# A change to a kernel

A Trainium2 kernel in raw Bass. Each change is traced through the code before it is run; then its result is given, and at the end why.

## The inputs

From the reference program:

~~~python
D_MODEL = 2048
BATCH = 1
SEQ = 512
DEPTH = 1
GRID_W = 64
CTX_LEN = 256
NORM_EPS = 1e-6
N_ADA = 6
D_LRU = D_MODEL // 2
LRU_HEADS = D_LRU // 128
LRU_BW = D_LRU // LRU_HEADS
CONV_W = 4
CONV_LEFT = 2
RGLRU_C = 8.0
D_POOL = D_MODEL // 4
POOL_WINDOWS = (2, 4, 8, 16)
N_POOL_GROUPS = len(POOL_WINDOWS)
POOL_GC = D_POOL // N_POOL_GROUPS
POOL_OUT_GC = D_MODEL // N_POOL_GROUPS
D_FOURIER = D_MODEL // 4
FOURIER_GROUPS = 4
FOURIER_GC = D_FOURIER // FOURIER_GROUPS
N_BRANCHES = 3
I_YA = D_LRU
I_XB = 2 * D_LRU
I_XC = I_XB + D_POOL
I_G = I_XC + D_FOURIER
D_IN = I_G + N_BRANCHES * D_MODEL
D_FF = ((8 * D_MODEL + 3 * 256 - 1) // (3 * 256)) * 256
kernel_name = "hybrid_gated_lru_pool_fourier_dit"
_drawn_inputs = setup_inputs
def setup_inputs(seed: int = 0) -> dict:
    key = jax.random.key(seed)
    ks = jax.random.split(key, 26)
    f32 = jnp.float32
    def nrm(k, shape, scale):
        return jax.random.normal(k, shape, f32) * scale
    a_init = jax.random.uniform(ks[15], (DEPTH, 2, D_LRU), f32, 0.9, 0.999) ** (1.0 / RGLRU_C)
    return {
        'x': nrm(ks[0], (BATCH, SEQ, D_MODEL), 1.0),
        'c': nrm(ks[1], (BATCH, D_MODEL), 1.0),
        'ctx': nrm(ks[2], (BATCH, CTX_LEN, D_MODEL), 1.0),
        'c_ctx': nrm(ks[3], (D_MODEL,), 1.0),
        'w_ada': nrm(ks[4], (DEPTH, D_MODEL, N_ADA * D_MODEL), 0.5 * D_MODEL ** -0.5),
        'b_ada': nrm(ks[5], (DEPTH, N_ADA * D_MODEL), 0.1),
        'norm1_g': 1.0 + nrm(ks[6], (DEPTH, D_MODEL), 0.05),
        'norm2_g': 1.0 + nrm(ks[7], (DEPTH, D_MODEL), 0.05),
        'w_in': nrm(ks[8], (DEPTH, D_MODEL, D_IN), D_MODEL ** -0.5),
        'conv_w': nrm(ks[9], (DEPTH, CONV_W, D_LRU), CONV_W ** -0.5),
        'conv_b': nrm(ks[10], (DEPTH, D_LRU), 0.02),
        'lru_wa': nrm(ks[11], (DEPTH, 2, LRU_HEADS, LRU_BW, LRU_BW), LRU_BW ** -0.5),
        'lru_ba': nrm(ks[12], (DEPTH, 2, LRU_HEADS, LRU_BW), 0.02),
        'lru_wx': nrm(ks[13], (DEPTH, 2, LRU_HEADS, LRU_BW, LRU_BW), LRU_BW ** -0.5),
        'lru_bx': nrm(ks[14], (DEPTH, 2, LRU_HEADS, LRU_BW), 0.02),
        'lru_lambda': jnp.log(a_init) - jnp.log1p(-a_init),
        'w_lru_out': nrm(ks[16], (DEPTH, D_LRU, D_MODEL), D_LRU ** -0.5),
        'w_pool': nrm(ks[17], (DEPTH, N_POOL_GROUPS, POOL_GC, POOL_OUT_GC), POOL_GC ** -0.5),
        'pool_scale': 1.0 + nrm(ks[18], (DEPTH, D_MODEL), 0.05),
        'w_fourier': nrm(ks[19], (DEPTH, D_FOURIER, D_MODEL), D_FOURIER ** -0.5),
        'b_gate': nrm(ks[20], (DEPTH, N_BRANCHES * D_MODEL), 0.02),
        'w_out': nrm(ks[21], (DEPTH, D_MODEL, D_MODEL), D_MODEL ** -0.5),
        'w_ffn_in': nrm(ks[22], (DEPTH, D_MODEL, 2 * D_FF), D_MODEL ** -0.5),
        'w_ffn_out': nrm(ks[23], (DEPTH, D_FF, D_MODEL), D_FF ** -0.5),
        'norm_f_g': 1.0 + nrm(ks[24], (D_MODEL,), 0.05),
    }
def setup_inputs(seed=0):
    import zlib
    import numpy as np
    out = dict(_drawn_inputs(seed))
    spreads = {}
    factors = {'norm2_g': 3.702, 'lru_ba': 55.615, 'lru_bx': 29.275, 'pool_scale': 7.342, 'b_gate': 8.0}
    for name, (base, spread) in spreads.items():
        noise = np.random.default_rng([zlib.crc32(name.encode()), seed]).standard_normal(out[name].shape)
        drawn = base * np.exp(spread * noise) if base else spread * noise
        out[name] = jnp.asarray(drawn.astype(out[name].dtype))
    for name, factor in factors.items():
        out[name] = (out[name] * factor).astype(out[name].dtype)
    return out
~~~

## The kernel

This version passes the check below. Parts that the changes do not touch are left out, as marked.

~~~python
from contextlib import ExitStack
import numpy as np
import concourse.bass as bass
from concourse import mybir
F32 = mybir.dt.float32
F32R = mybir.dt.float32r
ALU = mybir.AluOpType
ACT = mybir.ActivationFunctionType
ds = bass.ds
P = 128
D = 2048
T = 512
TC = 256
KT = D // P
# ... lines 15 to 26 left out
ADA_RING = 4
RANGES = ((0, 2), (2, 4), (6, 4), (10, 4), (14, 2))
PIECES = [(r, m) for r, (k0, nk) in enumerate(RANGES) for m in range(2 * nk)]
# ... lines 30 to 35 stand in the diff
TH = T // 2
ORDER = ("A11", "S2", "S1", "A22", "A12", "S3", "S4")
NG = NPAIR // 4
LAST = 3 * NG - 1
G_XA = 0
G_YX = G_XA + 16
G_MIX = G_YX + 32
G_OUT = G_MIX + 128
# ... lines 44 to 50 left out
C_BADA, C_N1, C_N2 = 0, 96, 112
C_BG, C_PS, C_CW, C_CB, C_NF = 128, 176, 192, 224, 232
C_BA, C_BX, C_LAM, C_C, C_CC = 248, 264, 280, 296, 312
NPRM = 328
PRM_ROWS = (128, 120, 80)
class Chain:
    def __init__(self, eng, sem):
        self.eng, self.sem, self.n, self.shift = eng, sem, 0, 0
    def link(self, ins):
        self.n += 1
        ins.then_inc(self.sem, 1)
        self.eng.wait_ge(self.sem, self.n + self.shift)
    def enter(self, i, start, per):
        self.at, self.per = self.n, per
# ... lines 65 to 68 left out
def build(nc, x, c, ctx_in, c_ctx, w_ada, b_ada, norm1_g, norm2_g, w_in, conv_w, conv_b, lru_wa, lru_ba,
          lru_wx, lru_bx, lru_lambda, w_lru_out, w_pool, pool_scale, w_fourier, b_gate, w_out,
          w_ffn_in, w_ffn_out, norm_f_g, consts, dft, out, x_fm):
    with ExitStack() as stack:
        kb = 1024
# ... lines 74 to 82 left out
        def sb(name, region, shape, dt=F32, off=0):
            return nc.alloc_sbuf_tensor_at(name, [P, *shape], dt, offset=where[region] + off)
# ... lines 85 to 153 left out
        four_lo = sb("four_lo", "yx", [4, T], F32R, 24 * kb)
        four_hi = sb("four_hi", "pf", [4, T], F32R)
        x_raw = sb("x_raw", "yx", [KT, T])
        x_tok = sb("x_tok", "u_hi", [4, D])
        ctx_tok = sb("ctx_tok", "hi", [2, D])
        squares = sb("squares", "pf", [D])
        xcs = sb("xcs", "pf", [2, 4, 256])
        sq = sb("sq", "pf", [2, T])
        sq_acc = sb("sq_acc", "pf", [2, T], F32, 4 * kb)
        diag2 = sb("diag2", "ada", [4, P], F32, 8 * kb)
        gate = sb("gate", "gate", [2, T])
# ... lines 165 to 174 stand in the diff
        ident, cs128, inv_cnt = const[:, 0:128], const[:, 128:384], const[:, 384:640]
        ones = misc("ones", [P])
        prm = misc("prm", [NPRM])
        cvec = misc("cvec", [KT, 2])
        mod1 = misc("mod1", [2, 2, KT])
        gsc1 = misc("gsc1", [2, KT])
        mod2 = misc("mod2", [64])
# ... lines 182 to 191 left out
        main = stack.enter_context(nc.psum_tensor("main", [P, 4, 512], F32))
        aux = stack.enter_context(nc.psum_tensor("aux", [P, 4, 512], F32))
        aux_flat = aux[:, :, :].rearrange("p b n -> p (b n)")
        def sem(name):
            return stack.enter_context(nc.semaphore(name))
# ... lines 197 to 203 left out
        ada2_landed = [sem(f"ada2_landed{s}") for s in range(2)]
# ... lines 205 to 207 left out
        hi_done, lo_done, unit_used = sem("hi_done"), sem("lo_done"), sem("unit_used")
# ... lines 209 to 213 left out
        root_done, diag_done, rstd_spread = sem("root_done"), sem("diag_done"), sem("rstd_spread")
# ... lines 215 to 219 left out
        tanh_done = sem("tanh_done")
# ... lines 221 to 227 left out
        ada2_used = [sem("ada2_used0"), sem("ada2_used1")]
        acc_used = sem("acc_used")
        m_hi, m_lo = sem("m_hi"), sem("m_lo")
# ... lines 231 to 268 left out
        ada_t = w_ada[0].rearrange("(c p) n -> p c n", p=P)
# ... lines 270 to 279 left out
        def _(sp):
            def unit(base, per, i, u, src, raw_only=False):
                if not (base == 0 and u < RING and isinstance(i, int) and i == 0):
                    sp.wait_ge(unit_used, base + u - RING + 1 + i * per)
                dst = w_raw[:, u % RING, 0, :] if raw_only else w_raw[:, u % RING, :, :]
                sp.dma_start(dst, src).then_inc(unit_landed[u % RING], 16)
            def ada_piece(n):
# ... lines 287 to 290 left out
                for t in range(2):
                    if nk == 4:
                        src, dst = ada_t[:, 2 * m:2 * m + 2, t * D + P * k0:t * D + P * k0 + 512], ada_pc[:, n % ADA_RING, :, t, :]
                    else:
                        src, dst = ada_t[:, 4 * m:4 * m + 4, t * D + P * k0:t * D + P * k0 + 256], ada_pq[:, n % ADA_RING, :, t, :]
                    sp.dma_start(dst, src).then_inc(ada_landed[n % ADA_RING], 16)
            def xa_unit(u):
                if u < 8:
                    q, j = u // 2, u % 2
                else:
                    q, j = u % 4, u // 4
                unit(0, 8, 0, u, in_t[:, UC * q:UC * q + UC, j * UN:j * UN + UN])
# ... lines 303 to 307 left out
            for n in range(32):
                ada_piece(n)
                if n in (1, 6, 22, 30):
# ... lines 311 to 328 stand in the diff
            window(7, 3, 1, G_YX + 28, 4, 0, 0)
            def mix(i):
                def gcols(branch):
                    return ds(i * UN + (I_G + branch * D), UN)
                u = 0
                for what in ("pool", "four", "lru"):
# ... lines 335 to 344 left out
                    elif what == "four":
                        src = four_t[:, :, ds(i // 2, 1), ds((i % 2) * UN, UN)]
                        unit(G_MIX, 16, i, u, src.rearrange("p c g n -> p c (g n)"))
                        u += 1
                    else:
                        for k in range(2):
                            src = lru_t[:, UC * k:UC * k + UC, ds(i // 2, 1), ds((i % 2) * UN, UN)]
# ... lines 352 to 354 left out
            with sp.Fori(1, 8) as i:
                mix(i)
            with sp.Fori(0, 4) as i:
                for j in range(2):
# ... lines 359 to 365 stand in the diff
            def up(base, per, i, b):
                for g in range(4):
                    col = (g % 2) * D_FF + (g // 2) * UN
                    for k in range(4):
                        src = ffi_t[:, UC * k:UC * k + UC, ds(b * (2 * UN) + col, UN)]
                        unit(base, per, i, 4 * g + k, src)
            def wino_load(p, c, b, v):
                k0 = 0 if v in ("A11", "S1", "S3") else HK
                col = (D_FF if v in ("S1", "S3", "A22") else 0) + 4 * P
                sp.dma_start(wf[b][v][:, :, :], ffi_t[:, k0:k0 + HK, ds(p * P + col, P)]).then_inc(raw_landed[b][v], 16)
            def hid_store(p, c, b):
                sp.wait_ge(hid_done, p + 1)
                sp.dma_start(hid_fm[:, ds(p + 4, 1), :].rearrange("p o n -> p (o n)"), hidb[:, b, :]).then_inc(hid_stored[b], 16)
# ... lines 379 to 395 left out
            for n, v in enumerate(("A11", "A12", "S3", "A22")):
                sp.wait_ge(unit_used, G_FF0 + 13 + n)
# ... lines 398 to 494 left out
        def _(act):
# ... lines 496 to 504 left out
            for r, first, src, n in rows:
                if len(src.shape) == 1:
                    src = src.rearrange("(a b) -> a b", b=P)
                elif len(src.shape) == 3:
                    src = src.rearrange("d h b -> (d h) b")
                else:
                    src = src.rearrange("d (a b) -> (d a) b", b=P)
# ... lines 512 to 547 left out
            def xa_out(i, j):
                act.wait_ge(unit_used, 7 + j if i == 0 else 8 + 4 * j + 4)
# ... lines 550 to 559 left out
            def decay(h, d):
# ... lines 561 to 563 left out
                act.activation(lb[:, d, :], aux_flat[:, 1280:2048], ACT.Tanh, bias=prm_h(C_BX, d, h), scale=0.5).then_inc(tanh_done, 1)
                act.wait_ge(tanh_done, h * 2 + d + 1)
                cc = c2[:, ds(hd, 1)]
                act.activation(lt[:, d, :], la[:, d, :], ACT.Tanh, bias=cc, scale=cc)
                act.activation(la[:, d, :], la[:, d, :], ACT.Exp, bias=cc, scale=cc).then_inc(decay_done, 1)
# ... lines 569 to 574 left out
            def gelu(h, p, copies):
                act.wait_ge(pair_free[p], copies)
                act.activation(yx[:, ds(h, 1), :], yx[:, ds(h, 1), :], ACT.Gelu_apprx_tanh).then_inc(gelu_done, 1)
            def product_hi(h):
                act.wait_ge(prod_done, h + 1)
                act.activation(act_r[:, ds(h, 1), 0, :], act_f[:, ds(h, 1), 1, :], ACT.Copy).then_inc(act_hi, 1)
# ... lines 581 to 586 stand in the diff
                        roots(h - 1)
                    if u == 2:
                        if not first:
                            act.wait_ge(lru_done, h)
                        decay(h, 0)
                    if u == 3:
                        if not first:
                            product_hi(h - 1)
                        decay(h, 1)
                act.wait_ge(unit_used, base + u0 + 4 + i * per)
                act.activation(yx[:, ds(h * 2, 2), :], main[:, 2 * p:2 * p + 2, :], ACT.Copy).then_inc(pair_free[p], 1)
            act.wait_ge(c2_ready, 1)
            act.wait_ge(x_stored, 16)
            window(0, 0, 0, G_YX, 4, 0, 0, first=True)
            with act.Fori(0, 3) as i:
                window(i * 2 + 1, i, 1, G_YX + 4, 8, i, 0)
                window(i * 2 + 2, i, 0, G_YX + 4, 8, i, 4)
# ... lines 604 to 618 stand in the diff
                act.wait_ge(unit_used, used)
                if k == 1:
# ... lines 621 to 629 left out
            def mix(i, u0=0, last=False):
                for u in range(u0, 16):
                    if u + 2 != POOL_AT:
# ... lines 633 to 642 stand in the diff
                    act.wait_ge(gate_used, 14)
                    act.wait_ge(unit_used, G_OUT - 2)
                    for k in range(14):
                        mixed_hi(k)
            roots(7)
# ... lines 648 to 655 stand in the diff
            branch_gate(0, 3, G_MIX + 4)
            chunk_out(0)
# ... lines 658 to 672 stand in the diff
            mix(7, 0, True)
            def out_steps(i, first=False, last=False):
                for u in range(8):
                    hi(G_OUT, 8, i, u + 2)
                    if first and u == 0:
# ... lines 678 to 683 stand in the diff
                        if not first:
                            act.wait_ge(sq_added, i * 2 + (j - 1))
                        dst = sq_acc if first and j == 0 else sq
                        rows = ds(i * 4 + 2 * j, 2)
# ... lines 688 to 701 left out
            act.activation(rmid[:, :], aux[:, 2, 0:4], ACT.Sqrt, bias=eps_t[:, :], scale=1.0 / D).then_inc(rms_ready, 1)
            for k in range(KT):
                act.wait_ge(v_aff, k + 1)
                act.activation(u_hi[:, k, :], v_f[:, k, :], ACT.Identity, bias=mod2[:, 16 + k:17 + k]).then_inc(v_hi, 1)
# ... lines 706 to 708 left out
            def silu_pair(pr, used):
                act.wait_ge(unit_used, G_FF0 + used)
# ... lines 711 to 845 left out
            for h in range(2):
# ... lines 847 to 858 left out
                for t in range(2):
                    src = main[:, 2 + t, :] if h == 0 else main[:, t, :]
# ... lines 861 to 863 left out
        def _(pe):
# ... lines 865 to 924 left out
            def xa_half(k, j):
# ... lines 926 to 931 left out
                if c == 3:
                    ins.then_inc(unit_used, 1)
# ... lines 934 to 939 stand in the diff
            turn_params()
# ... lines 941 to 982 left out
            early(3, *range(2, 8))
# ... lines 984 to 989 stand in the diff
                for k in range(4):
                    u = 8 + 4 * j + k
                    pe.wait_ge(lo_done, u + 1)
# ... lines 993 to 998 stand in the diff
                pe.wait_ge(conv_done, h + 1)
                if not isinstance(h, int) or h or d:
                    pe.wait_ge(tanh_done, h * 2 + d)
# ... lines 1002 to 1004 left out
                for ty in range(2):
                    w = gate_w[:, p, ty, d, :]
                    pe.matmul(aux[:, 2 * ty, TC:2 * TC], w, xcv[:, 0:TC], start=True, stop=True)
                    ins = pe.matmul(aux[:, 2 * ty + 1, :], w, xcv[:, TC:TCAT], start=True, stop=True)
                ins.then_inc(gates_done, 1)
            def window(h, hh, p, base, per, i, u0):
                pe.wait_ge(pair_free[p], hh + 2)
                for k in range(4):
# ... lines 1013 to 1018 stand in the diff
                window(i * 2 + 2, i + 1, 0, G_YX + 4, 8, i, 4)
            window(7, 3, 1, G_YX + 28, 4, 0, 0)
# ... lines 1021 to 1035 left out
            def fourier():
                pe.wait_ge(tanh_done, 16)
# ... lines 1038 to 1045 left out
            def mix(i, first=False):
                u = 0
                for j, what in enumerate(("g", "pool", "g", "four", "g", "lru")):
# ... lines 1049 to 1052 left out
                        pe.wait_ge(pair_free[p], i * 3 + (Q_MIX // 2 + j // 2))
                    if what == "g":
# ... lines 1055 to 1060 stand in the diff
                        landed(pe, G_MIX, 16, i, u)
                        pe.wait_ge(pool_done, 4)
                        for n in range(2):
                            ins = pe.matmul(main[:, 2 * p + n, :], w_raw[:, u % RING, 0, n * P:n * P + P],
                                            yx[:, ds(i // 2 + 8, 1), :].rearrange("p o n -> p (o n)"), start=True, stop=True)
                        ins.then_inc(unit_used, 1)
                        u += 1
                    elif what == "four":
                        pe.wait_ge(four_lo_done, 4)
                        unit(G_MIX, 16, i, u, p, lambda cc: (four_hi[:, cc, :], four_lo[:, cc, :]), True, True)
                        u += 1
                    else:
                        pe.wait_ge(act_lo, 8)
# ... lines 1074 to 1095 stand in the diff
                    pe.matmul(aux[:, 2, t:t + 1], sq_acc[:, n, t * P:t * P + P], ones[:, 0:1],
                              start=(n == 0 and t == 0), stop=False, skip_group_check=True)
# ... lines 1098 to 1104 left out
            pe.matmul(aux[:, 1, :], ones[:, :], diag2[:, :, :].rearrange("p t n -> p (t n)"), start=True, stop=True).then_inc(mid_spread, 1)
# ... lines 1106 to 1111 left out
            def up_first():
                for p in range(2):
                    pe.wait_ge(pair_free[p], Q_FF0 // 2)
                for k in range(3):
                    pe.wait_ge(lo_done, splits(G_FF0, 16, 0, 2 * k + 1))
                    for c in range(UC):
                        pe.wait_ge(v_lo, UC * k + c + 1)
                        for p in range(2):
                            for n in range(2):
                                kt = UC * k + c
                                ins = triple(main[:, 2 * p + n, :], (2 * k + p) % RING, c, n, u_hi[:, kt, :], u_lo[:, kt, :], kt == 0, False)
                            if c == UC - 1:
                                ins.then_inc(unit_used, 1)
                pe.wait_ge(v_lo, KT)
# ... lines 1126 to 1131 stand in the diff
                "A11": lambda k: (u_both[:, :, k, u_low], u_hi[:, k, u_low]),
                "A12": lambda k: (u_both[:, :, HK + k, u_low], u_hi[:, HK + k, u_low]),
# ... lines 1134 to 1229 left out
            last = splits_before(LAST)
# ... lines 1231 to 1282 left out
        def _(dve):
            chain = Chain(dve, dve_chain)
            link = chain.link
            def lo(base, per, i, u):
# ... lines 1287 to 1292 stand in the diff
            def raw_tile(i):
# ... lines 1294 to 1297 left out
                dve.wait_ge(root_done, i + 1)
                link(dve.reciprocal(rstd[:, i:i + 1], rstd[:, i:i + 1]))
                dve.tensor_scalar(diag[:, i, :], ident, rstd[:, i:i + 1], None, ALU.mult).then_inc(diag_done, 1)
# ... lines 1301 to 1303 left out
            dve.tensor_copy(prm[:, :], aux[:, 3, 0:NPRM]).then_inc(prm_ready, 1)
# ... lines 1305 to 1324 left out
            dve.tensor_scalar(c2[:, :], poly, 1e-20, -RGLRU_C / 2, ALU.max, ALU.mult).then_inc(c2_ready, 1)
# ... lines 1326 to 1330 left out
            def u_scale(k):
                dve.scalar_tensor_tensor(u_f[:, k, :], x_raw[:, k, :], gsc1[:, 0, k:k + 1], rstd_x[:, 0:T],
                                         ALU.mult, ALU.mult).then_inc(u_aff, 1)
                dve.scalar_tensor_tensor(ctx_f[:, k, :], ctx_f[:, k, :], gsc1[:, 1, k:k + 1], rstd_x[:, T:TCAT],
                                         ALU.mult, ALU.mult).then_inc(u_aff, 1)
            def u_low(k):
                for v, (f, l, h) in enumerate(((u_f, u_lo, u_hi), (ctx_f, ctx_lo, ctx_hi))):
                    dve.wait_ge(u_hi_done, 2 * k + v + 1)
                    dve.scalar_tensor_tensor(l[:, k, :], f[:, k, :], mod1[:, v, 0, k:k + 1], h[:, k, :].bitcast(F32),
                                             ALU.add, ALU.subtract).then_inc(u_lo_done, 1)
            for r, (k0, nk) in enumerate(RANGES):
# ... lines 1342 to 1360 left out
                if r in (0, 2, 3):
# ... lines 1362 to 1367 stand in the diff
            link(dve.memset(pad[:, :, PADX + T:PADX + T + 1], 0.0))
            def xa_out(i, j):
                dve.wait_ge(unit_used, 7 + j if i == 0 else 8 + 4 * j + 4)
                dve.tensor_copy(pad[:, 4 * i + 2 * j:4 * i + 2 * j + 2, 2:2 + TC],
# ... lines 1372 to 1381 stand in the diff
                row = ds(h, 1)
                def tap(k):
                    return prm[:, ds(h + (C_CW + 8 * k), 1)]
                if not isinstance(h, int) or h:
                    dve.wait_ge(gated, h * 2)
                for k in range(4):
                    for a, b, n in ((0, 0, TC), (TC, PADX - 2, T)):
                        src = pad[:, row, b + k:b + k + n].rearrange("p o n -> p (o n)")
# ... lines 1390 to 1397 left out
            def mid(h):
                for d in range(2):
# ... lines 1400 to 1402 left out
                    dve.scalar_tensor_tensor(lt[:, d, :], ld[:, :], 1.0, lt[:, d, :], ALU.add, ALU.mult).then_inc(q_done, 1)
            def gate_input(h):
                for d in range(2):
                    dve.wait_ge(tanh_done, h * 2 + d + 1)
                    dve.scalar_tensor_tensor(lb[:, d, :], lb[:, d, :], 1.0, xcv[:, :], ALU.add, ALU.mult).then_inc(gated, 1)
            def final(h):
# ... lines 1409 to 1420 left out
                dve.tensor_tensor(pad[:, ds(h, 1), 0:T].rearrange("p o n -> p (o n)"), lh[:, 0, :], lh[:, 1, :], ALU.add).then_inc(lru_done, 1)
            def product(h):
                dve.wait_ge(lru_done, h + 1)
                dve.wait_ge(gelu_done, h + 1)
                dve.tensor_tensor(act_f[:, ds(h, 1), 1, :], pad[:, ds(h, 1), 0:T], yx[:, ds(h, 1), :], ALU.mult).then_inc(prod_done, 1)
            def product_lo(h):
                dve.wait_ge(act_hi, h + 1)
                dve.tensor_tensor(act_r[:, ds(h, 1), 1, :], act_f[:, ds(h, 1), 1, :], act_r[:, ds(h, 1), 0, :].bitcast(F32), ALU.subtract).then_inc(act_lo, 1)
            def window(h, base, per, i, u0, first=False, last=False):
                for u in range(4):
                    lo(base, per, i, u0 + u + 2)
# ... lines 1432 to 1437 stand in the diff
                        gate_input(h)
                        if not last:
                            conv(h + 1)
                        if not first:
                            product_lo(h - 1)
# ... lines 1443 to 1448 stand in the diff
                chain.enter(i, 0, 22)
                window(i * 2 + 1, G_YX + 4, 8, i, 0)
                window(i * 2 + 2, G_YX + 4, 8, i, 4)
                chain.leave(3)
            window(7, G_YX + 28, 4, 0, 0, last=True)
            def pool_group(g):
# ... lines 1455 to 1460 left out
                src, dst, n = pw_a, pw_b, 80
                for k in range(g + 1):
                    n -= 1 << k
                    link(dve.tensor_tensor(dst[:, :, 0:n], src[:, :, 0:n], src[:, :, (1 << k):(1 << k) + n], ALU.add))
                    src, dst = dst, src
# ... lines 1466 to 1472 left out
            def four_out(g):
                cos, sin = aux[:, g, 1:NCOS - 1], aux[:, g, NCOS:T]
                dve.tensor_copy(four_f[:, g, 0:NCOS:NCOS - 1], aux[:, g, 0:NCOS:NCOS - 1])
                dve.tensor_copy(four_f[:, g, 1:NCOS - 1], sin)
# ... lines 1477 to 1493 stand in the diff
                dve.wait_ge(unit_used, i * 16 + (G_MIX + u + 1))
                dve.wait_ge(pair_free[0], i * 3 + (Q_MIX // 2 + k + 1))
                if k == 0:
                    for n in range(2):
                        ins = dve.scalar_tensor_tensor(mixed[:, ds(i * 2 + n, 1), :].rearrange("p o n -> p (o n)"),
# ... lines 1499 to 1501 left out
                else:
                    dve.tensor_tensor(gate[:, :, :], main[:, 2:4, :], gate[:, :, :], ALU.mult).then_inc(pair_free[1], 1)
# ... lines 1504 to 1506 left out
                    dve.tensor_tensor(dst, dst, gate[:, :, :], ALU.add).then_inc(gate_used, 1)
            def mixed_lo(k):
                dve.wait_ge(m_hi, k + 1)
                dve.tensor_tensor(u_lo[:, k, :], mixed[:, k, :], u_hi[:, k, :].bitcast(F32), ALU.subtract).then_inc(m_lo, 1)
            def mix(i, u0=0, last=False):
# ... lines 1512 to 1518 stand in the diff
                            mixed_lo(k)
                    if u in (4, 9, 15):
                        merge(i, u)
# ... lines 1522 to 1542 stand in the diff
            merge(0, 4)
# ... lines 1544 to 1557 stand in the diff
                return dve.scalar_tensor_tensor(mixed[:, ds(k, 1), :].rearrange("p o n -> p (o n)"), main[:, bank, :],
                                                mod2[:, ds(k, 1)], x_res[:, j, n, :], ALU.mult, ALU.add)
            def out_steps(i, first=False, last=False):
                for u in range(8):
                    lo(G_OUT, 8, i, u + 2)
                    j = u // 4
                    if first and u == 0:
# ... lines 1565 to 1571 stand in the diff
                        dve.wait_ge(sq_added, i * 2 + (j - 2))
                        dve.tensor_tensor(sq_acc[:, :, :], sq_acc[:, :, :], sq[:, :, :], ALU.add).then_inc(sq_added, 1)
                    if u % 4 == 3:
                        dve.wait_ge(res_landed[j], i * 16 + 16)
                        if last and j:
                            dve.wait_ge(half_done, 1)
                            residual(14, 2, 1, 0).then_inc(sq_first, 1)
                        dve.wait_ge(unit_used, i * 8 + (G_OUT + u + 1))
# ... lines 1580 to 1585 stand in the diff
            out_steps(3, last=True)
            dve.wait_ge(rms_ready, 1)
            link(dve.reciprocal(rmid[:, :], rmid[:, :]))
            for t in range(4):
                ins = dve.tensor_scalar(diag2[:, t, :], ident, rmid[:, t:t + 1], None, ALU.mult)
            ins.then_inc(mid_diag, 1)
            dve.wait_ge(mid_spread, 1)
            def v_scale(k):
                dve.scalar_tensor_tensor(v_f[:, k, :], mixed[:, k, :], gsc2[:, k:k + 1], aux[:, 1, :],
                                         ALU.mult, ALU.mult).then_inc(v_aff, 1)
            v_scale(0)
            for k in range(KT):
# ... lines 1598 to 1600 left out
                dve.scalar_tensor_tensor(u_lo[:, k, :], v_f[:, k, :], mod2[:, 16 + k:17 + k],
                                         u_hi[:, k, :].bitcast(F32), ALU.add, ALU.subtract).then_inc(v_lo, 1)
# ... lines 1603 to 1605 left out
            def token_sum(j):
# ... lines 1607 to 1611 left out
                for k in range(HK):
                    shift = dsh[:, k:k + 1] if j == 2 else mod2[:, 16 + HK + k:17 + HK + k]
                    src = v_f[:, HK + k, 0:TH] if j == 3 else v_f[:, HK + k, TH:T]
# ... lines 1615 to 1620 left out
            def hidden_pair(pr):
                dve.wait_ge(unit_used, G_FF0 + 8 * pr + 8)
                dve.wait_ge(pair_free[0], Q_FF0 // 2 + pr + 1)
                dve.tensor_tensor(hid0[:, pr, :, :], gate[:, :, :], main[:, 2:4, :], ALU.mult).then_inc(pair_free[1], 1)
# ... lines 1625 to 1658 left out
            def up_out(p, b):
                dve.wait_ge(product_done, p * 7 + 6)
                dve.scalar_tensor_tensor(ph, products(b, 1), -1.0, pa, ALU.mult, ALU.subtract).then_inc(h_done, 1)
# ... lines 1662 to 1664 left out
                dve.tensor_tensor(c21, products(b, 3), ph, ALU.add).then_inc(c21_done, 1)
# ... lines 1666 to 1668 left out
            def period(p, c, cn, b, first=False, last=False, extra=None):
# ... lines 1670 to 1681 left out
                dve.tensor_tensor(pg, products(b, 1), pa, ALU.add).then_inc(g_done, 1)
# ... lines 1683 to 1696 left out
            lo(G_FF0, 16, 0, 8)
            token_sum(2)
# ... lines 1699 to 1704 stand in the diff
                token_lo(u - 11)
# ... lines 1706 to 1835 left out
~~~

## The check

Each version is built for the chip and then run in the instruction-level simulator with its race detector on. The run must end, and the outputs must be finite and agree with the reference within bounds. A version can fail by a data race, a semaphore race, a deadlock, NaN or inf, wrong values, a read of memory that it has not written, or a refusal by the build. The simulator fills memory that was never written with NaN and refuses most reads of bytes that still belong to an earlier tile. The race detector takes semaphore waits and drains, with what follows from them, as order. Queue order serves between TensorE's matmuls and transposes, except in the row-tile case below; on another engine it does not order a compute instruction's write after an earlier compute instruction's read, whatever the distance. It also counts as data races, when nothing orders them, two engines on one PSUM bank and 32-partition quadrant, reads included; two matmuls from different row tiles of one tiling mode into one bank and quadrant; and two Pool instructions in which different Q7 cores both read or both write the same 16 partitions, the cores being counted from each operand's start partition. A wait on an engine's compute instruction covers its earlier compute instructions. Most reads of SBUF or PSUM bytes last written under another tensor's name are refused, padding included.

## Change 1, to the kernel above

~~~diff
--- before.py
+++ after.py
@@ -30,6 +30,7 @@
 RANGE_END = [2 * (k0 + nk) for k0, nk in RANGES]
 UC = 4
 UN = 256
+OUT_CHUNKS = {1: (0, 1), 2: (2, 3, 4), 3: (5, 6), 4: (7, 8, 9), 5: (10, 11, 12), 6: (13, 14, 15)}
 NPAIR = D_FF // P
 NWIN = NPAIR - 4
 HK = KT // 2
@@ -165,10 +166,11 @@
         cv32 = sb("cv32", "ada", [KT, 32])
         rstd_x = sb("rstd_x", "ada", [TCAT], F32, 2 * kb)
         diag = sb("diag", "ada", [6, P], F32, 5 * kb)
-        ada_row = sb("ada_row", "ada", [2, 256], F32, 8 * kb)
+        ada_row = sb("ada_row", "ada", [2, 256], F32, 5 * kb)
         gate_w = sb("gate_w", "gate", [2, 2, 2, P])
         dft_t = sb("dft_t", "mix", [4, T], F32, 16 * kb)
-        ada2_pc = sb("ada2_pc", "ada", [2, 1024])
+        ada2_pc = sb("ada2_pc", "pf", [2, 1024])
+        ada2_pw = sb("ada2_pw", "lru", [2, 1024])
         ada2_acc = sb("ada2_acc", "ada", [1024], F32, 8 * kb)
         x_res = sb("x_res", "ada", [2, 2, T])
         const = misc("const", [640])
@@ -311,18 +313,35 @@
                     first = 2 * (1, 6, 22, 30).index(n)
                     xa_unit(first)
                     xa_unit(first + 1)
+            def ada2(*chunks):
+                for n in chunks:
+                    i, cc, q = n // 16, n % 16, n % 2
+                    if n > 1:
+                        sp.wait_ge(ada2_used[q], n // 2)
+                    src = ada_t[:, cc, 2 * D + 1024 * i:2 * D + 1024 * i + 1024]
+                    sp.dma_start(ada2_pc[:, q, :], src).then_inc(ada2_landed[q], 16)
             sp.wait_ge(raw_out, 16)
             sp.dma_start(x_fm, x_raw[:, :, :]).then_inc(x_stored, 16)
-            for u in range(8, 16):
+            sp.wait_ge(root_done, 6)
+            ada2(*range(4))
+            xa_unit(8)
+            xa_unit(9)
+            ada2(*range(4, 16))
+            xa_unit(10)
+            xa_unit(11)
+            for u in range(12, 16):
+                ada2(*range(4 * u - 32, 4 * u - 28))
                 xa_unit(u)
-            def window(h, hh, p, base, per, i, u0):
+            def window(h, hh, p, base, per, i, u0, first=False):
                 if not isinstance(h, int) or h >= 2:
                     sp.wait_ge(gates_done, h * 2 - 2)
                 sp.dma_start(gate_w[:, p, 0, :, :], lru_wa[0][:, ds(h, 1), :, :].rearrange("d h i j -> (h i) d j")).then_inc(gw_landed[p], 16)
                 sp.dma_start(gate_w[:, p, 1, :, :], lru_wx[0][:, ds(h, 1), :, :].rearrange("d h i j -> (h i) d j")).then_inc(gw_landed[p], 16)
                 for u in range(4):
+                    if first:
+                        ada2(*range(32 + 4 * u, 36 + 4 * u))
                     unit(base, per, i, u0 + u, in_t[:, UC * u:UC * u + UC, ds(h * UN + I_YA, UN)])
-            window(0, 0, 0, G_YX, 4, 0, 0)
+            window(0, 0, 0, G_YX, 4, 0, 0, True)
             with sp.Fori(0, 3) as i:
                 window(i * 2 + 1, i, 1, G_YX + 4, 8, i, 0)
                 window(i * 2 + 2, i + 1, 0, G_YX + 4, 8, i, 4)
@@ -359,7 +378,6 @@
                     for k in range(4):
                         unit(G_OUT, 8, i, 4 * j + k, out_t[:, UC * k:UC * k + UC, ds((i * 2 + j) * UN, UN)])
                         if k == 1:
-                            sp.wait_ge(ada2_used[j], 64)
                             sp.wait_ge(x_stored, 16)
                             sp.wait_ge(pair_free[j], i + Q_OUT // 2)
                             sp.dma_start(x_res[:, j, :, :], x_fm[:, ds(i * 4 + 2 * j, 2), :]).then_inc(res_landed[j], 16)
@@ -581,6 +599,11 @@
             def window(h, hh, p, base, per, i, u0, first=False):
                 for u in range(4):
                     hi(base, per, i, u0 + u + 2)
+                    if u == 0:
+                        for q in range(2):
+                            act.wait_ge(ada2_used[q], h + 24)
+                            src = ada_t[:, ds(h * 2 + q, 1), 2 * D + 3072:2 * D + 4096]
+                            act.dma_start(ada2_pc[:, q, :], src.rearrange("p o n -> p (o n)")).then_inc(ada2_landed[q], 16)
                     if u == 1 and not first:
                         gelu(h - 1, 1 - p, hh + 3)
                     if u == 0 and not first:
@@ -604,15 +627,13 @@
             window(7, 3, 1, G_YX + 28, 4, 0, 0)
             def chunk_out(t):
                 p = (Q_FOUR + 1 + t) % 2
+                if t == 0:
+                    act.wait_ge(ada2_used[1], 32)
                 if t >= 2:
                     act.wait_ge(chunk_used, t - 1)
                 act.wait_ge(chunk_ready, t + 1)
                 act.activation(xcs[:, t % 2, :, :], main[:, 2 * p:2 * p + 2, :].rearrange("p b (g n) -> p (b g) n", n=256),
                                ACT.Copy).then_inc(pair_free[p], 1)
-            def ada2(i, cc):
-                q = cc % 2
-                act.wait_ge(ada2_used[q], i * 8 + cc // 2)
-                act.dma_start(ada2_pc[:, q, :], ada_t[:, cc, ds(i * 1024 + 2 * D, 1024)]).then_inc(ada2_landed[q], 16)
             def branch_gate(i, u, used):
                 k = (3, 8, 13).index(u)
                 branch = (1, 2, 0)[k]
@@ -633,10 +654,6 @@
                         hi(G_MIX, 16, i, u + 2)
                     if u == 1:
                         act.activation(spare[:, :], eps_t[:, :], ACT.Sigmoid)
-                    if u == 0:
-                        ada2(i, 0)
-                    if u < 15:
-                        ada2(i, u + 1)
                     if u in (3, 8, 13):
                         branch_gate(i, u, i * 16 + (G_MIX + u + 1))
                 if last:
@@ -648,8 +665,6 @@
             hi(G_MIX, 16, 0, 2)
             gelu(7, 1, 6)
             hi(G_MIX, 16, 0, 3)
-            ada2(0, 0)
-            ada2(0, 1)
             product_hi(7)
             act.activation(spare[:, :], eps_t[:, :], ACT.Sigmoid)
             hi(G_MIX, 16, 0, 5)
@@ -658,15 +673,11 @@
             chunk_out(1)
             hi(G_MIX, 16, 0, 6)
             chunk_out(2)
-            ada2(0, 2)
             hi(G_MIX, 16, 0, 7)
             chunk_out(3)
-            for u in (3, 4, 5):
-                ada2(0, u)
             for g in range(4):
                 act.wait_ge(four_done, g + 1)
                 act.activation(four_hi[:, g, :], four_f[:, g, :], ACT.Copy).then_inc(four_hi_done, 1)
-            ada2(0, 6)
             mix(0, 6)
             with act.Fori(1, 7) as i:
                 mix(i)
@@ -678,6 +689,11 @@
                         act.wait_ge(gate_used, 16)
                         for k in range(14, KT):
                             mixed_hi(k)
+                        act.wait_ge(unit_used, G_OUT)
+                    for cc in OUT_CHUNKS.get(u, ()):
+                        q = cc % 2
+                        act.wait_ge(ada2_used[q], i * 8 + (32 + cc // 2))
+                        act.dma_start(ada2_pw[:, q, :], ada_t[:, cc, ds(i * 1024 + (2 * D + 4096), 1024)]).then_inc(ada2_landed[q], 16)
                     if u == 3 or (u == 7 and not last):
                         j = u // 4
                         act.wait_ge(pair_free[j], i + (Q_OUT // 2 + 1))
@@ -934,6 +950,11 @@
             def early(r, *which):
                 for i in which:
                     xa_half(RANGES[r][0] + i // 2, i % 2)
+            def spread(i):
+                pe.wait_ge(ada2_used[1], i * 8 + 8)
+                for t in range(8):
+                    ins = pe.matmul(aux[:, 2, ds(i * 8 + t, 1)], ada2_acc[:, t * P:t * P + P], ones[:, 0:1], start=True, stop=True)
+                ins.then_inc(acc_used, 1)
             pe.wait_ge(const_landed, 16)
             for i in range(3):
                 turn_tile(i)
@@ -984,6 +1005,7 @@
             for j in range(2):
                 for k in (14, 15):
                     xa_half(k, j)
+            spread(0)
             for j in range(2):
                 pe.wait_ge(pair_free[j], 1)
                 pe.wait_ge(ctx_free[j], 1)
@@ -993,6 +1015,8 @@
                     for n in range(2):
                         for cc in range(UC):
                             ins = xa_step(u % RING, cc, UC * k + cc, j, n)
+                        if u == 12 and n == 0:
+                            spread(1)
                     ins.then_inc(unit_used, 1)
             def gates(h, hh, p, d):
                 pe.wait_ge(gw_landed[p], hh * 32 + 32)
@@ -1013,6 +1037,7 @@
                     unit(base, per, i, u0 + k, p, u_of(k), k == 0, k == 3)
                     if k in (1, 2):
                         gates(h, hh, p, k - 1)
+            spread(2)
             window(0, 0, 0, G_YX, 4, 0, 0)
             with pe.Fori(0, 3) as i:
                 window(i * 2 + 1, i, 1, G_YX + 4, 8, i, 0)
@@ -1055,6 +1080,9 @@
                         for k in range(4):
                             unit(G_MIX, 16, i, u, p, u_of(k), k == 0, k == 3)
                             u += 1
+                            if first and j == 0 and k == 0:
+                                pe.wait_ge(tanh_done, 16)
+                                spread(3)
                         if first and j == 0:
                             fourier()
                     elif what == "pool":
@@ -1074,22 +1102,22 @@
                         for k in range(2):
                             unit(G_MIX, 16, i, u, p, lambda cc: (act_r[:, UC * k + cc, 0, :], act_r[:, UC * k + cc, 1, :]), k == 0, k == 1)
                             u += 1
-                pe.wait_ge(ada2_used[1], i * 8 + 8)
-                for t in range(8):
-                    ins = pe.matmul(aux[:, 0, ds(i * 8 + t, 1)], ada2_acc[:, t * P:t * P + P], ones[:, 0:1], start=True, stop=True)
-                ins.then_inc(acc_used, 1)
             mix(0, True)
             with pe.Fori(1, 8) as i:
                 mix(i)
-            def out_proj(i, last=False):
+            def out_proj(i, first=False, last=False):
                 for j in range(2):
                     pe.wait_ge(pair_free[j], i + Q_OUT // 2)
                     for k in range(4):
-                        pe.wait_ge(m_lo, UC * k + UC)
+                        if first and j == 0:
+                            pe.wait_ge(m_lo, UC * k + UC)
                         unit(G_OUT, 8, i, 4 * j + k, j, u_of(k), k == 0, k == 3, half_done if last and j and k == 3 else None)
-            with pe.Fori(0, 3) as i:
+                        if not first and j == 0 and k == 0:
+                            spread(i + 3)
+            out_proj(0, first=True)
+            with pe.Fori(1, 3) as i:
                 out_proj(i)
-            out_proj(3, True)
+            out_proj(3, last=True)
             pe.wait_ge(sq_added, 6)
             for n in range(2):
                 for t in range(4):
@@ -1126,6 +1154,7 @@
                 for p in range(2):
                     unit(G_FF0, 16, 0, 6 + p, p, u_of(3), False, True)
             up_first()
+            spread(7)
             up(G_FF0, 16, 0, Q_FF0, 2, 2)
             u_low, u_high = slice(0, TH), slice(TH, T)
             moving = {
@@ -1287,6 +1316,23 @@
                 s = u % RING
                 dve.wait_ge(hi_done, splits(base, per, i, u))
                 dve.tensor_tensor(w_lo[:, s], w_raw[:, s], w_hi[:, s].bitcast(F32), ALU.subtract).then_inc(lo_done, 1)
+            def ada2(buf, i, cc, k, first):
+                q = cc % 2
+                dve.wait_ge(ada2_landed[q], i * 128 + 16 * (cc // 2 + 1))
+                if first:
+                    dve.wait_ge(acc_used, i)
+                    ins = dve.tensor_scalar(ada2_acc[:, :], buf[:, q, :], cvec[:, k, 0:1], None, ALU.mult)
+                else:
+                    dve.wait_ge(ada2_used[1 - q], i * 8 + (cc + 1) // 2)
+                    ins = dve.scalar_tensor_tensor(ada2_acc[:, :], buf[:, q, :], cvec[:, k, 0:1], ada2_acc[:, :], ALU.mult, ALU.add)
+                ins.then_inc(ada2_used[q], 1)
+            def ada2_early(*chunks):
+                for n in chunks:
+                    ada2(ada2_pc, n // 16, n % 16, n % 16, n % 16 == 0)
+            def mod2_out(a, b):
+                dve.wait_ge(acc_used, b)
+                return dve.tensor_tensor(mod2[:, 8 * a:8 * b], aux[:, 2, 8 * a:8 * b],
+                                         prm[:, C_BADA + 32 + 8 * a:C_BADA + 32 + 8 * b], ALU.add)
             dve.memset(ones[:, :], 1.0)
             dve.memset(eps_t[:, :], EPS)
             dve.memset(cv32[:, :, :], 0.0).then_inc(cv_zeroed, 1)
@@ -1362,6 +1408,8 @@
                     u = 2 * (0, 2, 3).index(r) + 2
                     lo(0, 8, 0, u)
                     lo(0, 8, 0, u + 1)
+                if r == 3:
+                    ada2_early(*range(4))
             dve.wait_ge(ada_used, 32)
             dve.memset(pad[:, :, 0:2], 0.0)
             dve.memset(pad[:, :, 2 + TC:PADX], 0.0)
@@ -1372,10 +1420,12 @@
                                 aux[:, j, :].rearrange("p (n t) -> p n t", t=TC)).then_inc(ctx_free[j], 1)
             lo(0, 8, 0, 8)
             lo(0, 8, 0, 9)
+            ada2_early(*range(4, 16))
             xa_out(0, 0)
             xa_out(0, 1)
             for u in range(8, 16):
                 lo(0, 8, 0, u + 2)
+                ada2_early(*range(4 * u - 16, 4 * u - 12))
                 if u % 4 == 3:
                     xa_out(1, u // 4 - 2)
             def conv(h):
@@ -1432,6 +1482,18 @@
                     if u == 0 and not first:
                         mid(h - 1)
                         final(h - 1)
+                    if u == 1:
+                        dve.wait_ge(ada2_landed[0], h * 16 + 400)
+                        if first:
+                            ada2(ada2_pc, 3, 0, 0, True)
+                        else:
+                            dve.wait_ge(ada2_used[1], h + 24)
+                            dve.scalar_tensor_tensor(ada2_acc[:, :], ada2_pc[:, 0, :], cvec[:, ds(h * 2, 1), 0:1].rearrange("p o n -> p (o n)"),
+                                                     ada2_acc[:, :], ALU.mult, ALU.add).then_inc(ada2_used[0], 1)
+                        dve.wait_ge(ada2_landed[1], h * 16 + 400)
+                        dve.wait_ge(ada2_used[0], h + 25)
+                        dve.scalar_tensor_tensor(ada2_acc[:, :], ada2_pc[:, 1, :], cvec[:, ds(h * 2 + 1, 1), 0:1].rearrange("p o n -> p (o n)"),
+                                                 ada2_acc[:, :], ALU.mult, ALU.add).then_inc(ada2_used[1], 1)
                     if u == 2 and not first:
                         product(h - 1)
                     if u == 3:
@@ -1443,6 +1505,7 @@
             for j in range(2):
                 dve.wait_ge(pair_free[j], 2)
                 dve.wait_ge(ctx_free[j], 2)
+            mod2_out(0, 3)
             conv(0)
             window(0, G_YX, 4, 0, 0, first=True)
             with dve.Fori(0, 3) as i:
@@ -1477,17 +1540,6 @@
                 link(dve.tensor_copy(four_f[:, g, NCOS:T], sin[:, ::-1]))
                 dve.tensor_tensor(four_f[:, g, 1:NCOS - 1], cos, four_f[:, g, 1:NCOS - 1], ALU.add)
                 dve.tensor_tensor(four_f[:, g, NCOS:T], cos[:, ::-1], four_f[:, g, NCOS:T], ALU.subtract).then_inc(four_done, 1)
-            def ada2(i, u):
-                q = u % 2
-                dve.wait_ge(ada2_landed[q], i * 128 + 16 * (u // 2 + 1))
-                if u == 0:
-                    dve.wait_ge(acc_used, i)
-                    ins = dve.tensor_scalar(ada2_acc[:, :], ada2_pc[:, q, :], cvec[:, u, 0:1], None, ALU.mult)
-                else:
-                    dve.wait_ge(ada2_used[1 - q], i * 8 + (u + 1) // 2)
-                    ins = dve.scalar_tensor_tensor(ada2_acc[:, :], ada2_pc[:, q, :], cvec[:, u, 0:1],
-                                                   ada2_acc[:, :], ALU.mult, ALU.add)
-                ins.then_inc(ada2_used[q], 1)
             def merge(i, u):
                 k = (4, 9, 15).index(u)
                 dst = mixed[:, ds(i * 2, 2), :]
@@ -1512,7 +1564,6 @@
                 for u in range(u0, 16):
                     if u + 2 != POOL_AT:
                         lo(G_MIX, 16, i, u + 2)
-                    ada2(i, u)
                     if last and u == 15:
                         dve.wait_ge(gate_used, 14)
                         for k in range(14):
@@ -1522,21 +1573,17 @@
             mid(7)
             lo(G_MIX, 16, 0, 2)
             final(7)
+            mod2_out(3, 4)
             lo(G_MIX, 16, 0, 3)
             product(7)
-            ada2(0, 0)
-            ada2(0, 1)
             pool_group(0)
             product_lo(7)
             lo(G_MIX, 16, 0, 5)
             pool_group(1)
             lo(G_MIX, 16, 0, 6)
             pool_group(2)
-            ada2(0, 2)
             pool_group(3)
             lo(G_MIX, 16, 0, 7)
-            ada2(0, 3)
-            ada2(0, 4)
             dve.wait_ge(chunk_used, 4)
             for g in range(4):
                 four_out(g)
@@ -1544,14 +1591,12 @@
             for g in range(4):
                 dve.wait_ge(four_hi_done, g + 1)
                 dve.tensor_tensor(four_lo[:, g, :], four_f[:, g, :], four_hi[:, g, :].bitcast(F32), ALU.subtract).then_inc(four_lo_done, 1)
-            ada2(0, 5)
             mix(0, 6)
             with dve.Fori(1, 7) as i:
                 mix(i)
             mix(7, 0, True)
             def second_modulation():
-                dve.wait_ge(acc_used, 8)
-                link(dve.tensor_tensor(mod2[:, :], aux[:, 0, 0:64], prm[:, C_BADA + 32:C_BADA + 96], ALU.add))
+                link(mod2_out(4, 7))
                 dve.scalar_tensor_tensor(gsc2[:, :], mod2[:, 32:48], 1.0, prm[:, C_N2:C_N2 + 16], ALU.add, ALU.mult)
                 link(dve.tensor_tensor(dsh[:, :], mod2[:, 16 + HK:32], mod2[:, 16:16 + HK], ALU.subtract))
             def residual(k, bank, j, n):
@@ -1565,7 +1610,7 @@
                         dve.wait_ge(gate_used, 16)
                         for k in range(14, KT):
                             mixed_lo(k)
-                    if first and u == 1:
+                    if last and u == 1:
                         second_modulation()
                     if u % 4 == 1 and not first:
                         dve.wait_ge(sq_done, i * 2 + j)
@@ -1580,6 +1625,8 @@
                         if not (last and j):
                             residual(i * 4 + 2 * j, 2 * j, j, 0)
                         residual(i * 4 + (2 * j + 1), 2 * j + 1, j, 1).then_inc(pair_free[j], 1)
+                    for cc in OUT_CHUNKS.get(u, ()):
+                        ada2(ada2_pw, i + 4, cc, cc, cc == 0)
             out_steps(0, first=True)
             with dve.Fori(1, 3) as i:
                 out_steps(i)
@@ -1699,6 +1746,7 @@
             lo(G_FF0, 16, 0, 9)
             token_sum(3)
             hidden_pair(0)
+            mod2_out(7, 8)
             lo(G_FF0, 16, 0, 10)
             for u in range(11, 15):
                 lo(G_FF0, 16, 0, u)
~~~

### Trace

1. Inventory, in diff order.
 - Constants: `OUT_CHUNKS` maps out-step u to chunks 0 to 15.
 - Allocations: `ada_row` moves to ada+5 KiB, `ada2_pc` moves to pf, and `ada2_pw` is new in lru. `ada2_acc` stays at ada+8 KiB.
 - SP: 48 chunks are loaded early under `ada2_used`, starting after `root_done` 6. The wait `ada2_used[j], 64` before `x_res` is removed.
 - ACT: group 3 loads sit in the windows. Groups 4 to 7 load into `ada2_pw` in the out steps. `chunk_out(0)` waits for `ada2_used[1]` 32. Old loads are removed.
 - PE: `spread(i)` now writes aux bank 2 and is called for 0 to 7 at eight places. The block in `mix` is removed. `out_proj` is split.
 - DVE: the `ada2` helpers and `mod2_out` are new, with accumulation in the xa phase, windows and out steps. The `mod2` write is split into (0,3), (3,4), (4,7) and (7,8).

2. Chunk counts. SP loads 0 to 47, 24 per slot, so each landed semaphore reaches 384. Window h waits for `h * 16 + 400`: 400 at h=0, 448 at h=3, 512 at h=7. ACT's load waits for `ada2_used[q] >= h + 24`. After h=7 each slot has 32 uses. The out steps wait for `i * 8 + (32 + cc // 2)`, from 32 at i=0 to 63 at i=3, cc=15. DVE's `ada2(ada2_pw, i + 4, ...)` waits for landed 528 at i=0, cc=0, which is 33 loads. The counts agree.

3. Can SP and DVE block each other in the xa phase? DVE covers 4 to 15 after `lo` 8 and 9, and SP queued xa units 8 and 9 before those chunks. DVE u=8 takes 16 to 19 after `lo` 10; SP issues units 10 and 11 first. At u=12 DVE needs chunk 32, and `acc_used` 2 from `spread(1)`. That needs `ada2_used[1] >= 16`, which chunk 31 gives at DVE u=11. PE reaches unit 12 with `lo_done` 13, given at DVE u=10. Chunk 32 is loaded after unit 15, which waits only for earlier units. At u=15 chunks 44 to 47 follow the load of unit 18, whose ring wait rests on units already split. No cycle appears.

4. Does `ada2_pc` in pf meet `squares` or `xcs`? SP waits for `root_done` 6, after the square work. ACT's `chunk_out(0)` waits for `ada2_used[1]` 32, the last window read, which covers slot 0 on DVE too. `four_hi` and `sq` come later. That closes. For `ada2_pw` in lru, ACT first waits for `unit_used` G_OUT, after all LRU consumers. Other names in that region are in left-out lines.

5. Bank 2 columns: `spread(0..2)` fills 0 to 23. `mod2_out(0, 3)` reads them before `conv(0)`, and `gates` waits for `conv_done`, so DVE's read comes first. `spread(3)` waits for `tanh_done` 16, so ACT no longer reads `aux_flat[:, 1280:2048]`. Could `fourier` overwrite columns 24 to 31 before `mod2_out(3, 4)`? PE reaches it after k=3, which needs the `lo(G_MIX, 16, 0, 3)` that DVE issues after `mod2_out(3, 4)`. A wait on an engine's compute instruction covers its earlier compute instructions, so it is ordered.

6. Later bank 2 uses: `spread(4)`, `spread(5)`, `spread(6)` run in `out_proj` 1, 2, 3. `second_modulation` at i=3, u=1 waits for `acc_used` 7 and reads columns 32 to 55. PE's square sums wait for `sq_added` 6, after that DVE read. They clear only written-bits; the Trainium skill's PSUM page says `first_mm` clears bits, not data, and each spread column is one complete matmul. `residual` uses mod2 columns below 16, ready from step 5.

7. The accumulator's own slot. For group n the first chunk waits for `acc_used` n, so `spread(n-1)` has read it. Group 7 starts at `out_steps(3)` u=1 with `acc_used` 7 and ends with chunk 15 at u=6. Its reader is `spread(7)`, placed after `up_first()`. Who else writes ada+8 KiB between those points?

8. The two allocations:
 `diag2 = sb("diag2", "ada", [4, P], F32, 8 * kb)` covers 4·128·4 = 2048 bytes, ada+8192 to ada+10240.
 `ada2_acc = sb("ada2_acc", "ada", [1024], F32, 8 * kb)` covers ada+8192 to ada+12288.
 So `diag2` is `ada2_acc[:, 0:512]`, exactly the operands of spread t=0 to 3.
 The old program read all eight groups in `mix`, before `diag2` was written.

9. Order of events now. DVE finishes `out_steps(3)`, waits for `rms_ready`, and writes `diag2[:, t, :]` for t=0 to 3, then increments `mid_diag`. PE multiplies `diag2` into aux bank 1 and increments `mid_spread`. DVE then makes `v_f` and increments `v_lo`. PE's `up_first` waits for `v_lo` up to KT, and only afterwards executes `spread(7)`. Could `spread(7)` run before the diag2 write? No: PE queue order places it behind `up_first`, whose `v_lo` waits depend on `mid_spread` and thus on `diag2`. No line rewrites `ada2_acc` afterwards, since group 7 is the last.

10. Consequently the first matmul of `spread(7)`, t=0, reads `ada2_acc[:, 0:128]`, bytes last written as `diag2[:, 0, :]`. The `ada2_used[1] >= 64` wait is met and hides nothing. The overwrite and the read are ordered through `mid_diag`, `mid_spread` and `v_lo`, so this is not an unordered pair. Data would be diagonal rstd values, and `mod2[:, 56:60]` would be wrong; the check refuses the read before that matters.

11. Remaining places. `ada_row` at 5 to 7 KiB lies over `diag` (5 to 8 KiB), whose use is in the norm setup; its writers are in left-out lines. `x_res` covers ada 0 to 8 KiB and does not touch the accumulator, so its removed wait is not needed by the moved pieces. Operands are legal: fp32 tensors in SBUF, one PSUM input in `mod2_out`, HWDGE loads from ACT.

12. Weighing: semaphores, chunk counts and bank 2 order close. The `diag2` over `ada2_acc` overlap is met on every schedule, at `spread(7)`. The forecast is a refused read of bytes that hold another tensor's data, with wrong values the secondary reading.

Verdict before the run: it reads memory that it has not written, or goes out of bounds (chance of passing: 4 in 100).

### Result

The version read memory that it had not written, or went out of bounds.

~~~text
RuntimeError: Attempt to read data for sbuf tensor ada2_acc_171 (id: 128) accessed memory that's potentially conflicting with
  - diag2_161 (line 85, 
~~~

## Trying a fix

Steps 7 to 10 found this fault: `ada2_acc`, read by `spread(7)` after `up_first()`, holds `diag2` bytes at ada+8 KiB; the message, cut after "line 85,", names both. The last group must be read before `diag2` is written. Directly after `out_proj(3, last=True)` needs no extra space or semaphore.

~~~diff
--- before.py
+++ after.py
@@ -1119,4 +1119,5 @@
                 out_proj(i)
             out_proj(3, last=True)
+            spread(7)
             pe.wait_ge(sq_added, 6)
             for n in range(2):
@@ -1155,5 +1156,4 @@
                     unit(G_FF0, 16, 0, 6 + p, p, u_of(3), False, True)
             up_first()
-            spread(7)
             up(G_FF0, 16, 0, Q_FF0, 2, 2)
             u_low, u_high = slice(0, TH), slice(TH, T)
~~~

Chunk 15 arrives at u=6 of `out_steps(3)`, which needs nothing from PE behind the new place, so no cycle appears. The square sums and `rms_ready` then order the read before the `diag2` write. Columns 56 to 63 must survive until `mod2_out(7, 8)`: the printed square sums use columns 0 to 3, and `first_mm` keeps data. The remaining risk is a left-out write to bank 2, or a second fault that the refusal hid. Chance of passing: 82 in 100.

The patched version passed the check.

The run confirms that reading group 7 before the `diag2` write cures the fault, and it met no second one; the patched version was not run on a chip. That `rms_ready` follows the square sums rests on a wait of ACT in left-out lines. "The last group must be read before `diag2` is written" is too strong: separate bytes for the two tensors would also serve. Given up is the wait's place behind `up_first()`: PE now waits for chunk 15 before the square sums.

## Why change 1 failed

The deciding rule, from the stated check, refuses most reads of bytes last written under another tensor's name, and the matmul operands of `spread(7)` are such a read. The old kernel shared these bytes too; there the spread block inside `mix` had read all eight groups before they changed owner.

A chip would compute `mod2[:, 56:60]` from diagonal values instead of the accumulated modulation (not run). The order follows from the code's semaphores, so this is real harm; the consumers of those columns are left out.

The trace in hindsight. The forecast was right. Steps 8 to 10 decided it, and they hold. Recounted: 4·128·4 = 2048 bytes for `diag2`, 1024·4 = 4096 for `ada2_acc`; 24 loads per slot give 384; the last use wait is 3·8+32+7 = 63; the landed wait 528 is 33 loads; `spread(7)` fills columns 56 to 63. One count in step 1 is false: `spread` is called at six places in the code, not eight, since `spread(i + 3)` in `out_proj` serves groups 4, 5 and 6; nothing rests on it. "They clear only written-bits" in step 6 is too wide: the square sums also write columns 0 to 3 of bank 2, whose spread values DVE had already read in `mod2_out(0, 3)`. Steps 4 and 11 left the other names in lru and the writers of `ada_row` to left-out lines; the patched version, which keeps both placements, settles these for the simulator.

To carry over. When a change moves a read of a tensor later in the program, list every tensor placed on its bytes and check whether one is written between the write that the read needs and the read, even where the semaphore counts all agree.
